# A change to a kernel

A Trainium2 kernel in raw Bass. Each change is traced through the code before it is run; then its result is given, and at the end why.

## The inputs

From the reference program:

~~~python
D_MODEL = 1024
BATCH = 1
SEQ = 256
DEPTH = 1
N_HEADS = 8
HEAD_DIM = 64
ATTN_WIDTH = N_HEADS * HEAD_DIM
ATTN_SCALE = HEAD_DIM ** -0.5
IDX_HEADS = 8
IDX_DIM = 64
IDX_SCALE = (IDX_HEADS ** -0.5) * (IDX_DIM ** -0.5)
TOPK_MAX = 256
Q_BLOCK = 128
CONV_CH = 512
CONV_WIDTH = 31
N_BRANCH = 2
N_BUCKETS = 32
MAX_DISTANCE = 128
N_EXPERTS = 32
TOP_K_EXPERTS = 4
D_EXPERT = 1024
SWIGLU_LIMIT = 7.0
SWIGLU_ALPHA = 1.702
PLE_DIM = 256
LN_EPS = 1e-5
DEEPNORM_ALPHA = (2 * DEPTH) ** 0.25
DEEPNORM_BETA = (8 * DEPTH) ** -0.25
IN_SPLITS = [ATTN_WIDTH, ATTN_WIDTH, ATTN_WIDTH, IDX_HEADS * IDX_DIM, IDX_DIM, IDX_HEADS,
             2 * CONV_CH, D_MODEL, D_MODEL]
IN_COLS = sum(IN_SPLITS)
kernel_name = "hybrid_dsa_conformer_moe_block"
_drawn_inputs = setup_inputs
def setup_inputs(seed: int = 0) -> dict:
    key = jax.random.key(seed)
    ks = jax.random.split(key, 26)
    f32 = jnp.float32
    def nrm(k, shape, fan_in, scale=1.0):
        return jax.random.normal(k, shape, f32) * (scale * fan_in ** -0.5)
    def small(k, shape, s=0.02):
        return jax.random.normal(k, shape, f32) * s
    L = DEPTH
    return {
        "x": jax.random.normal(ks[0], (BATCH, SEQ, D_MODEL), f32),
        "p": jax.random.normal(ks[1], (DEPTH, BATCH, SEQ, PLE_DIM), f32),
        "w_in": nrm(ks[2], (L, D_MODEL, IN_COLS), D_MODEL),
        "b_in": small(ks[3], (L, IN_COLS)),
        "w_o_attn": nrm(ks[4], (L, ATTN_WIDTH, D_MODEL), ATTN_WIDTH),
        "w_dw": nrm(ks[5], (L, CONV_WIDTH, CONV_CH), CONV_WIDTH),
        "b_dw": small(ks[6], (L, CONV_CH)),
        "conv_ln_g": 1.0 + small(ks[7], (L, CONV_CH)),
        "conv_ln_b": small(ks[8], (L, CONV_CH)),
        "w_o_conv": nrm(ks[9], (L, CONV_CH, D_MODEL), CONV_CH),
        "w_out": nrm(ks[10], (L, D_MODEL, D_MODEL), D_MODEL, DEEPNORM_BETA),
        "ln1_g": 1.0 + small(ks[11], (L, D_MODEL)),
        "ln1_b": small(ks[12], (L, D_MODEL)),
        "w_router": nrm(ks[13], (L, D_MODEL, N_EXPERTS), D_MODEL),
        "b_router": small(ks[14], (L, N_EXPERTS), 0.01),
        "w_gate_up": nrm(ks[15], (L, N_EXPERTS, D_MODEL, 2 * D_EXPERT), D_MODEL),
        "b_gate_up": small(ks[16], (L, N_EXPERTS, 2 * D_EXPERT)),
        "w_down": nrm(ks[17], (L, N_EXPERTS, D_EXPERT, D_MODEL), D_EXPERT, DEEPNORM_BETA),
        "b_down": small(ks[18], (L, N_EXPERTS, D_MODEL)),
        "w_ple_gate": nrm(ks[19], (L, D_MODEL, D_MODEL), D_MODEL),
        "w_ple_proj": nrm(ks[20], (L, PLE_DIM, D_MODEL), PLE_DIM, DEEPNORM_BETA),
        "ln2_g": 1.0 + small(ks[21], (L, D_MODEL)),
        "ln2_b": small(ks[22], (L, D_MODEL)),
        "rel_bias": small(ks[23], (N_BUCKETS, N_HEADS), 0.5),
    }
def setup_inputs(seed=0):
    import zlib
    import numpy as np
    out = dict(_drawn_inputs(seed))
    spreads = {}
    factors = {'b_dw': 3.281,
     'conv_ln_g': 4.217,
     'conv_ln_b': 4.547,
     'b_router': 3.382,
     'b_gate_up': 8.0,
     'b_down': 6.627,
     'ln2_g': 2.748,
     'ln2_b': 2.828}
    for name, (base, spread) in spreads.items():
        noise = np.random.default_rng([zlib.crc32(name.encode()), seed]).standard_normal(out[name].shape)
        drawn = base * np.exp(spread * noise) if base else spread * noise
        out[name] = __import__('jax').numpy.asarray(drawn.astype(out[name].dtype))
    for name, factor in factors.items():
        out[name] = (out[name] * factor).astype(out[name].dtype)
    return out
~~~

## The kernel

This version passes the check below. Parts that the changes do not touch are left out, as marked.

~~~python
import concourse.bass as bass
from concourse import mybir
from contextlib import ExitStack
import math
import numpy as np
D, S, P = 1024, 256, 128
NT = S // P
KD = D // P
H, HD = 8, 64
TOPK = min(256, S // 4)
IDX_SCALE = (8 ** -0.5) * (64 ** -0.5)
CW, CC = 31, 512
TAPS = 6
assert (CW - 1) % TAPS == 0
NB = 32
NE, TOPE = 32, 4
PD = 256
CAP = 64
WIDE = 2 * CAP
LIMIT, SW_ALPHA = 7.0, 1.702
EPS = 1e-5
ALPHA = 2 ** 0.25
NEG = -1.0e30
BELOW = -3.0e38
TAKEN = -3.4e38
NOT_THERE = 3.4e38
NMORE = (S - WIDE) // CAP
MORE = NMORE * NE
LIST = NT * P * TOPE // CAP
RANK = 3 * NE + LIST + 1
Q0, K0, V0, QI0 = 0, 512, 1024, 1536
KI0, WI0, CA0, CG0, GA0, GC0, IN_COLS = 2048, 2112, 2120, 2632, 3144, 4168, 5192
NS = 12
ES = 11
SLOT = 2048
PAIR = 2 * SLOT
FRONT = ([("in", QI0, 256), ("in", QI0 + 256, 256), ("in", KI0, 72)]
# ... lines 38 to 43 left out
NF = len(FRONT)
CPE = 6
TILES = ["qi"] * 4 + ["q"] * 4 + ["k"] * 4 + ["a", "a", "g", "g"] * 2 + ["ga"] * 8 + ["gc"] * 8
def rel_bucket_onehot():
    dist = (S - 1) - np.arange(S + P)
    d = np.maximum(dist, 1).astype(np.float32)
    large = 16 + (np.log(d / np.float32(16)) / np.float32(math.log(128 / 16)) * np.float32(16)).astype(np.int32)
    bucket = np.where(dist < 16, dist, np.minimum(large, NB - 1))
    return ((bucket[None, :] == np.arange(NB)[:, None]) & (dist >= 0)[None, :]).astype(np.float32)
def further_passes():
    return np.stack([np.repeat(WIDE + CAP * np.arange(NMORE), NE), np.tile(np.arange(NE), NMORE)], axis=1).astype(np.float32)
class Tally:
    def __init__(self, start=0):
        self.n = start
    def up(self, k=1):
        self.n += k
        return self.n
def program(nc, x, xT, pT, w_in, bT, bki, b_in, w_oa, w_oc, w_out, dwT, convT, ln1T, ln1g, ln1b, w_r, b_r,
            w_gu, bguT, w_dn, b_dn, w_pg, w_pp, ln2g, ln2b, relb, onehot, passes, out, table):
    F32, I32 = mybir.dt.float32, mybir.dt.int32
    ALU, ACT, AX = mybir.AluOpType, mybir.ActivationFunctionType, mybir.AxisListType
    ctx = ExitStack()
    with ctx:
        def sb(name, shape, dt=F32):
            return ctx.enter_context(nc.sbuf_tensor(name, shape, dt))
        def sem(name):
            return ctx.enter_context(nc.semaphore(name))
        ring = sb("ring", [P, NS, SLOT])
        arena = sb("arena", [P, 31575])
        bank = [ctx.enter_context(nc.psum_tensor(f"bank{i}", [P, 512], F32)) for i in range(8)]
        def view(at, n):
            return arena[:, at:at + n]
        x1 = view(0, 2048).rearrange("p (t d) -> p t d", t=NT)
        x_sb = x1
        SC = 2048
        U = CW - 1 + S
# ... lines 80 to 92 left out
        XT = view(SC, 1024).rearrange("p (k q c) -> p k q c", k=KD, q=2)
# ... lines 94 to 102 left out
        EX = 8192
# ... lines 104 to 110 left out
        def wiT_at(t):
            return wiT[:, t * P:(t + 1) * P]
# ... lines 113 to 123 left out
        NC = P // H
# ... lines 125 to 128 left out
        ident, upper, ones = view(o, P), view(o + 2 * P, P), view(o + 3 * P, P)
# ... lines 130 to 146 left out
        NEP = NE + 2
# ... lines 148 to 159 left out
        stats4 = view(o + 1895, 48).rearrange("p (t a b) -> p t a b", t=NT, a=4)
        assert o + 1943 + 512 <= 31575
        relb_sb = sb("relb_sb", [NB, H])
        wr_sb = sb("wr_sb", [P, KD, NE])
        sel = sb("sel", [P, 4 * CAP])[:, :].rearrange("p (t q c) -> p t q c", t=NT, q=2)
        ln1_col = sb("ln1_col", [P, 2 * KD])
        route_sum = sb("route_sum", [P, 2 * NE])
        route_bias = view(EX + 20224, KD * NE).rearrange("p (k e) -> p k e", k=KD)
        picked = sb("picked", [P, NT, NE])
        more = sb("more", [1, LIST + 1], I32)
        wide = sb("wide", [1, NE], I32)
        total = [[bank[2 * t + n] for n in range(2)] for t in range(NT)]
        gate_sum, up_sum, gate_turned, up_turned = bank[4], bank[5], bank[6], bank[7]
        e_in = [sem(f"expert_slot{i}_in") for i in range(ES)]
        more_out = sem("more_out")
        arrived = [sem(f"slot{i}_arrived") for i in range(NS)]
        chunk_used = sem("chunk_used")
        small_in, late_in = sem("small_in"), sem("late_in")
        xT_in, x_in = [sem(f"xT_in{i}") for i in range(4)], sem("x_in")
        first_in = [sem(f"first_in{i}") for i in range(4)]
        warm_ready, no_index = sem("warm_ready"), sem("no_index")
        relb_in, relb_copied = sem("relb_in"), sem("relb_copied")
        tab_out, bias_in, ln_in = sem("tab_out"), sem("bias_in"), sem("ln_in")
        bias_masked = sem("bias_masked")
        consts = sem("consts")
        pool_chain = sem("pool_chain")
        v_chain = sem("v_chain")
        tile_done, tile_out = sem("tile_done"), sem("tile_out")
        wi_done, wi_out, ki_out, wiT_out = sem("wi_done"), sem("wi_out"), sem("ki_out"), sem("wiT_out")
        dots_done, relu_out, relu_used = sem("dots_done"), sem("relu_out"), sem("relu_used")
        score_masked = sem("score_masked")
# ... lines 191 to 233 left out
        def wslot(i):
            return ring[:, i % NS, :]
        def w_view(i):
            what, _, n = FRONT[i]
            kt = 4 if what in ("oa", "oc") else KD
            return wslot(i)[:, 0:kt * n].rearrange("p (k c) -> p k c", k=kt)
        src = {"in": w_in, "oa": w_oa, "oc": w_oc, "out": w_out}
        def wait_chunk(eng, i):
            eng.wait_ge(arrived[i % NS], 16 * (i // NS + (i % NS > 0)))
        def front_used(i):
            what, c0, n = FRONT[i]
            if c0 == KI0:
                return wi_done, 1
            if c0 in (V0, V0 + 256) and what == "in":
                return v_done, 2 + 2 * (c0 > V0)
            if what == "in":
                return tile_done, 2 * sum(w == "in" and b != KI0 and not V0 <= b < QI0 for w, b, _ in FRONT[:i + 1])
            if what == "out":
                return mix_done, 2 + c0 // 256
            return y_done, 4 * (i - FRONT.index(("oa", 0, 512)) + 1)
        PP_E = NE - 4
        PP = PP_E * CPE
        NG = NE * CPE + 1
        NMP = NG + 2
        slots, turn_of, slot_no, last_in, filled = list(range(ES)), [0] * ES, [], [], []
        for n in range(NMP + CPE):
            i = slots.pop(0)
            last_in.append(max([m for m in range(n) if slot_no[m] == i], default=-1))
            turn_of[i] += 1
            slot_no.append(i)
            filled.append(16 * turn_of[i])
            if n != PP:
                slots.append(i)
        def slot_of(n):
            i = slot_no[n]
            if i >= NS // 2:
                return extra[i - NS // 2]
            i = 2 * (((NF + 1) // 2 + i) % (NS // 2))
            return ring[:, i:i + 2, :].rearrange("p a d -> p (a d)")
        def load_no(e, c):
            return e * CPE + c + (1 if e >= PP_E else 0)
        def pair_source(e, c):
            if c < 4:
                return w_gu[bass.ds(e, 1), c * 256:(c + 1) * 256, :].rearrange("e (p r) d -> p (e r d)", r=2)
            return w_dn[bass.ds(e, 1), (c - 4) * 512:(c - 3) * 512, :].rearrange("e (p r) d -> p (e r d)", r=4)
        def load_pair(sp, n, e, c):
            sp.dma_start(slot_of(n), pair_source(e, c)).then_inc(e_in[slot_no[n]], 16)
        def pair_read(n):
            e, c = divmod(n - (1 if n > PP else 0), CPE)
            if c == 3:
                return gu_done, 2 * e + 2
            if c == CPE - 1:
                return d_done, 3 * e + 2
            return chunk_used, e * (CPE - 2) + (c + 1 if c < 4 else c)
        lng2, lnb2 = slot_of(NG - 2)[:, 0:D], slot_of(NG - 2)[:, D:2 * D]
        wpp = slot_of(PP)[:, 0:2 * D].rearrange("p (k d) -> p k d", k=2)
        pple = slot_of(PP)[:, 2 * D:4 * D].rearrange("p (t d) -> p t d", t=NT)
        h_sb = slot_of(NG - 1)[:, 0:2 * D].rearrange("p (t d) -> p t d", t=NT)
        hT = slot_of(NG - 1)[:, 2 * D:4 * D].rearrange("p (k t) -> p k t", k=KD)
        x1_rows = x1.rearrange("p t (c m r) -> p t c r m", c=4, r=2)
        h_rows = h_sb.rearrange("p t (c m r) -> p t c r m", c=2, r=4)
        def pg_view(k, j):
            return slot_of(NG + k // 4)[:, (k % 4) * D + j * 256:(k % 4) * D + (j + 1) * 256]
        def mix_bank(t, j):
            if t == 0:
                return bank[4 + j // 2][:, (j % 2) * 256:(j % 2) * 256 + 256]
            return bank[(6, 7, 2, 3)[j]][:, 0:256]
        def turn_bank(t, j):
            return bank[((0, 1, 4, 5), (4, 5, 4, 5))[t][j]]
        def gate_bank(t, j):
            return bank[4 * t + j][:, 0:256]
        def gather(pe, b=4, ks=range(KD)):
            for k in ks:
                for t in range(NT):
                    mm = pe.matmul(bank[b + k // 4][:, (k % 4) * P:(k % 4 + 1) * P], x1_rows[:, t, k // 2, k % 2, :],
                                   sel[:, t, :, :], start=(t == 0), stop=(t == NT - 1))
                if k % 4 == 3:
                    mm.then_inc(gath_done, 1)
        def first_gather(pe, t, ks):
            for k in ks:
                if t == 1 and k % 4 == 0:
                    pe.wait_ge(x1_ready, 3 + k // 4)
                mm = pe.matmul(bank[2 - 2 * t + k // 4][:, (k % 4) * P:(k % 4 + 1) * P], x1_rows[:, t, k // 2, k % 2, :],
                               sel[:, t, :, :], start=True, stop=True)
                if k % 4 == 3:
                    mm.then_inc((gath_first, gath_done)[t], 1)
        def turn_gates(pe, of):
            for t in range(NT):
                mm = pe.transpose(up_turned[:, t * P:(t + 1) * P], of[:, t].rearrange("p h c -> p (h c)"), ident)
            return mm
        def product(pe, to, rows, w, first, last):
            for half in range(2):
                mm = pe.matmul(to[half * CAP:(half + 1) * CAP, :], rows, w[:, half * 512:(half + 1) * 512],
                               start=first, stop=last)
            return mm
        def turn(pe, rows, to):
            blocks = rows.rearrange("p (m r) -> p r m", r=4)
            for j in range(4):
                mm = pe.transpose(to[:, j * P:(j + 1) * P], blocks[:, j, :], ident)
            return mm
        def down_rows(a, i, r):
            at = r * P + i * CAP
            return a[:, at:at + CAP]
        def combine(pe, q, first=False, last=False, done=None):
            for t in range(NT):
                for n in range(2):
                    a = n * CAP
                    mm = pe.matmul(total[t][n][:, :], G2[a:a + CAP, q, t * P:(t + 1) * P], ysb[a:a + CAP, :],
                                   start=first, stop=last)
                    if done is not None:
                        mm.then_inc(done, 1)
            return mm
        def bias_of(e, g, f, n):
            at = g * 8 + f
            return bgu[:, bass.ds(e, 1), at:at + n].rearrange("p e f -> p (e f)").unsqueeze(2).to_broadcast([P, n, CAP])
        def by_bias(a, n):
            return a.rearrange("p (f c) -> p f c", f=n)
        def swiglu(v, e, b, of_gate, of_up, to, two, n=None):
# ... lines 352 to 360 left out
            for j in range(2):
# ... lines 362 to 369 left out
                else:
                    i.then_inc(selb_ready, 3)
                    v.wait_ge(selb_ready, (e if n is None else n) * 3 + 3)
                nc.vector.tensor_scalar(up[:, at], up[:, at], LIMIT, -LIMIT, ALU.min, ALU.max
                                        ).then_inc(sw_step, 1 if j else 1 + skip)
                v.wait_ge(sw_step, r * 6 + 3 + 2 * j)
                v.wait_ge(sig_in, r + 1)
# ... lines 377 to 381 left out
        def sigmoid(a, e, b, two):
            r = e * 2 + b
            a.wait_ge(sig_in, r + 1)
            a.activation(sg, gt, ACT.Sigmoid, scale=SW_ALPHA).then_inc(sig_out, 1 if two else 2)
        def one_hot(v, first):
            nc.vector.tensor_tensor(sel[:, :, :, :],
                                    iota_c[:, 0:CAP].unsqueeze(1).unsqueeze(1).to_broadcast([P, NT, 2, CAP]),
                                    slot1[:, :, bass.ds(first, 2)].unsqueeze(3).to_broadcast([P, NT, 2, CAP]),
                                    ALU.is_equal).then_inc(sel_ready, 1)
        def first_one_hot(v, t, done):
            nc.vector.tensor_tensor(sel[:, t, :, :], iota_c[:, 0:CAP].unsqueeze(1).to_broadcast([P, 2, CAP]),
                                    slot1[:, t, 0:2].unsqueeze(2).to_broadcast([P, 2, CAP]),
                                    ALU.is_equal).then_inc(done, 1)
        def gates_by_slot(v, first, n0):
            v.wait_ge(sel_ready, n0)
            for q in range(2):
                for t in range(NT):
                    nc.vector.tensor_tensor(
                        selg[:, q, t, :, :], sel[:, t, q:q + 1, :].to_broadcast([P, 2, CAP]),
                        gate[:, t, bass.ds(first + q, 1)].unsqueeze(2).to_broadcast([P, 2, CAP]),
                        ALU.mult).then_inc(selg_ready if (q, t) == (1, 1) else selg_part, 1)
        def select(v, first, n0):
            one_hot(v, first)
            gates_by_slot(v, first, n0)
        def select_second(v, e, q):
# ... lines 407 to 413 left out
            for t in range(NT):
                nc.vector.tensor_tensor(
                    selg[:, q, t, :, :], sel_b[:, t, :].unsqueeze(1).to_broadcast([P, 2, CAP]),
                    gate[:, t, bass.ds(e, 1)].unsqueeze(2).to_broadcast([P, 2, CAP]),
                    ALU.mult).then_inc(selg_part if t == 0 else selb_ready, 1)
        def xt_out(a, n, b0=4):
            for b in range(2):
                a.wait_ge(gath_done, (n - 1) * 2 + (b + 1))
                a.activation(XT[:, 4 * b:4 * b + 4, :, :], bank[b0 + b][:, :].rearrange("p (k q c) -> p k q c", k=4, q=2),
                             ACT.Identity).then_inc(xt_half if b == 0 else xt_ready, 1)
        def read_flag(eng, flag, e):
            if e == 1:
                eng.wait_ge(more_out, 1)
            eng.reg_load(flag, wide[0:1, e:e + 1] if e < NE else more[0:1, LIST:LIST + 1])
        with nc.Block() as block:
            @block.sync
            def _(sp):
# ... lines 431 to 442 left out
                def early(n):
                    load_pair(sp, n, n // CPE, n % CPE)
                def into_ring(n):
                    for i in (NF + 2 * n - NS + 1, NF + 2 * n - NS + 2):
                        sp.wait_ge(*front_used(i if i < NF else i - NS))
                    early(n)
                into_ring(0)
# ... lines 450 to 467 left out
                for n in range(ES, NG):
                    sp.wait_ge(*pair_read(last_in[n]))
                    if n == PP:
                        sp.dma_start(wpp, w_pp.rearrange("(k p) d -> p k d", p=P)).then_inc(e_in[slot_no[n]], 16)
                    else:
                        load_pair(sp, n, *divmod(n - (1 if n > PP else 0), CPE))
                for m in range(2):
                    n = NG + m
                    sp.wait_ge(*pair_read(last_in[n]))
                    sp.dma_start(slot_of(n), w_pg[m * 512:(m + 1) * 512, :].rearrange("(p r) d -> p (r d)", r=4)
                                 ).then_inc(e_in[slot_no[n]], 16)
                sp.wait_ge(*pair_read(NG - 2))
                sp.dma_start(lng2, ln2g.partition_broadcast(P)).then_inc(ln_in, 16)
# ... lines 481 to 495 left out
            def _(g):
                n = Tally()
                g.memset(ident, 0.0).then_inc(pool_chain, 1)
                g.memset(upper, 1.0).then_inc(pool_chain, 1)
                g.memset(u_sb[:, :, 0:CW - 1], 0.0).then_inc(consts, 1)
# ... lines 501 to 505 left out
                g.iota(iota_c, [[1, WIDE]], base=1, channel_multiplier=0,
                       allow_small_or_imprecise_dtypes=True).then_inc(consts, 1)
                g.iota(iota_e, [[1, NE]], base=0, channel_multiplier=0,
                       allow_small_or_imprecise_dtypes=True).then_inc(consts, 1)
                g.wait_ge(pool_chain, 2)
                g.affine_select(out=ident, in_=ident, compare_op=ALU.not_equal, fill=1.0, base=0,
# ... lines 512 to 533 left out
            def _(pe):
                tiles = Tally()
                def two(i, lo=0):
                    wait_chunk(pe, i)
                    for j in range(2):
                        n = tiles.n
                        if n >= 4:
                            pe.wait_ge(tile_out, n - 3)
                        w = w_view(i)
                        for k in range(KD):
                            mm = pe.matmul(bank[n % 4][:, lo:S], w[:, k, j * P:(j + 1) * P], xT_sb[:, k, lo:S],
                                           start=(k == 0), stop=(k == KD - 1))
                        mm.then_inc(tile_done, 1)
                        tiles.up()
# ... lines 548 to 561 left out
                pe.wait_ge(relb_copied, 1)
                pe.matmul(bank[7][:, 0:S + P], relb_copies, oneh_sb[:, :], start=True, stop=True).then_inc(tab_done, 1)
                two(1, TOPK)
                wait_chunk(pe, 2)
# ... lines 566 to 579 left out
                def dots(g):
# ... lines 581 to 588 left out
                    for h in (g, g + 1):
                        a = (h % 2) * 64
                        pe.matmul(bank[4 + h % 4][:, P:3 * P], qiT[a:a + 64, h // 2, P:S], kiT[a:a + 64, 0:S],
                                  start=True, stop=True).then_inc(dots_done, 1)
                dots(0)
                dots(2)
# ... lines 595 to 609 left out
                for g in range(0, H, 2):
# ... lines 611 to 618 left out
                    for h in (g, g + 1):
                        a = (h % 2) * 64
                        pe.matmul(bank[4 + h % 4][:, P:3 * P], qT[a:a + 64, h // 2, P:S], kT[a:a + 64, h // 2, :],
                                  start=True, stop=True).then_inc(lg_done, 1)
                for i in range(10, 17):
                    two(i)
                def turn_probs(h):
                    if h >= 2:
                        pe.wait_ge(pt_out, h - 1)
                    for j, at in enumerate((0, P, 2 * P)):
                        mm = pe.transpose(bank[4 + h % 2][:, j * P:(j + 1) * P], logit[:, h, at:at + P], ident)
                    mm.then_inc(pt_done, 1)
                def times_values(g):
                    pe.wait_ge(pt_out, g + 2)
                    for lo, t, first, last in ((0, 0, True, True), (P, 0, True, False), (S, 1, False, True)):
                        for h in (g, g + 1):
                            a, to = (h % 2) * 64, slice(min(lo, P), min(lo, P) + P)
                            mm = pe.matmul(bank[6][a:a + 64, to], v_sb[:, t, h * 64:h * 64 + 64],
                                           pT_h[:, h % 2, lo:lo + P], start=first, stop=last)
                            if lo == S:
                                mm.then_inc(pv_done, 1)
                pe.wait_ge(sums_ready, 2)
                pe.wait_ge(lg_out, 8)
                pe.matmul(bank[7][:, 0:2 * NE], ones, route_sum[:, :], start=True, stop=True).then_inc(sums_done, 1)
                pe.wait_ge(probs_ready, 2)
                for g in range(0, H, 2):
# ... lines 645 to 650 left out
                    if g == 4:
                        pe.wait_ge(conv_y, 1)
                        pe.matmul(bank[7][:, 0:S], ones, ch_sum, start=True, stop=True).then_inc(mean_done, 1)
                pe.wait_ge(sq_ready, 1)
                pe.wait_ge(mean_out, 1)
                pe.matmul(bank[7][:, 0:S], ones, ch_sum, start=True, stop=True).then_inc(var_done, 1)
                pe.wait_ge(attn_out, 4)
                pe.wait_ge(tile_out, 36)
                def project(i0, rhs, n0):
                    for c in range(8):
                        i = i0 + c // 4
                        if c % 4 == 0:
                            wait_chunk(pe, i)
                        n = n0 + c
                        if n >= 4:
                            pe.wait_ge(y_out, n - 3)
                        for k in range(4):
                            mm = pe.matmul(bank[n % 4][:, 0:S], w_view(i)[:, k, (c % 4) * P:(c % 4 + 1) * P],
                                           rhs[:, k, :], start=(k == 0), stop=(k == 3))
                        mm.then_inc(y_done, 1)
# ... lines 671 to 673 left out
                def mix(t, j, ks=range(KD)):
                    for k in ks:
                        if t == 0 and k == 0:
                            wait_chunk(pe, 25 + j)
                        if t == 0 and j == 0:
                            pe.wait_ge(merged_ready, k + 1)
                        mm = pe.matmul(mix_bank(t, j), merged[:, k, t * P:(t + 1) * P], w_view(25 + j)[:, k, :],
                                       start=(k == 0), stop=(k == KD - 1))
                    if k == KD - 1 and (t == 1 or j == 3):
                        mm.then_inc(mix_done, 1)
                def turn_res(t, j):
                    pe.wait_ge(res_ready, 4 * t + j + 1)
                    if t == 1:
                        pe.wait_ge(rt_out, 3 + j)
                    for k in range(2):
                        mm = pe.transpose(turn_bank(t, j)[:, k * P:(k + 1) * P],
                                          res[:, t, (2 * j + k) * P:(2 * j + k + 1) * P], ident)
                    mm.then_inc(rt_done, 1)
                def route(t, ks):
                    for k in ks:
                        if k % 2 == 0:
                            pe.wait_ge(rt_out, 4 * t + k // 2 + 1)
                        mm = pe.matmul(bank[t][:, 0:NE], resT[:, k, t * P:(t + 1) * P], wr_sb[:, k, :],
                                       start=(k == 0), stop=(k == KD - 1))
                    if k == KD - 1:
                        mm.then_inc(rl_done, 1)
# ... lines 700 to 712 left out
                pe.wait_ge(mask_ready, 1)
                pe.matmul(bank[6][:, 0:NE], upper, mask[:, 0, 0:NE], start=True, stop=True).then_inc(cum_done, 1)
                mix(1, 3, range(4, KD))
                def keep_clock(n):
                    for _ in range(n):
                        pe.matmul(bank[0][:, 0:S], ident, resT[:, 0, :], start=True, stop=True)
# ... lines 719 to 726 left out
                pe.wait_ge(mask_ready, 2)
                pe.matmul(bank[6][:, NE:2 * NE], upper, mask[:, 1, 0:NE], start=False, stop=True).then_inc(cum_done, 1)
                for t in range(NT):
                    pe.matmul(bank[4][0:1, 0:NE], ones[:, 0:1], mask[:, t, 0:NE], start=(t == 0), stop=(t == NT - 1))
# ... lines 731 to 744 left out
                def rank_further():
                    pe.matmul(bank[6][0:MORE, RANK:RANK + 1], upper[0:MORE, 0:MORE], need, start=True, stop=True
                              ).then_inc(rank_done, 1)
                def first_gates(done):
                    pe.wait_ge(selg_ready, 1)
                    turn_gates(pe, selg[:, 0]).then_inc(sgt_done, done)
                top = nc.cur_bb
                def list_further():
                    pe.wait_ge(more_ready, 2)
                    pe.matmul(bank[6][0:1, 3 * NE:3 * NE + LIST], expert_no, place, start=True, stop=True)
                    pe.matmul(bank[6][0:1, 3 * NE + LIST:3 * NE + LIST + 1], need, ones[0:MORE, 0:1], start=True,
                              stop=True).then_inc(list_done, 1)
                def pair(n):
                    pe.wait_ge(e_in[slot_no[n]], filled[n])
                    return slot_of(n)
                def use_gate_up(e, q, weights, wait_xt=False):
                    def part(k, g, w):
                        return product(pe, (gate_sum, up_sum)[g], XT[:, k, q, :], w[:, g * 1024:(g + 1) * 1024],
                                       k == 0, k == KD - 1)
                    for k in range(KD - 2):
                        if k % 2 == 0:
                            w = weights(k // 2)
                        if wait_xt and k == 2:
                            first_gather(pe, 1, range(4, KD))
                            rank_further()
                        if wait_xt and k % 4 == 0:
                            pe.wait_ge((xt_half, xt_ready)[k // 4], 1)
                        if wait_xt and k == 4:
                            first_gates(3)
                        at = slice(k % 2 * SLOT, (k % 2 + 1) * SLOT)
                        part(k, 0, w[:, at])
                        mm = part(k, 1, w[:, at])
                        if k % 2 == 1:
                            mm.then_inc(chunk_used, 1)
                    if wait_xt:
                        list_further()
                        pe.wait_ge(g2_out, 3)
                        turn_bias(up_turned)
                    w = weights(3)
                    for g in range(2):
                        part(KD - 2, g, w[:, 0:SLOT])
                        part(KD - 1, g, w[:, SLOT:PAIR]).then_inc(gu_done, 1)
                def use_gate_up_twice(e, q, weights):
                    for k in range(KD):
                        if k % 2 == 0:
                            pair_w = weights(k // 2)
                        w = pair_w[:, k % 2 * SLOT:(k % 2 + 1) * SLOT]
                        for g, to in enumerate((gate_turned, up_turned)):
                            product(pe, to, XT_b[:, k, :], w[:, g * 1024:(g + 1) * 1024], k == 0, k == KD - 1)
                        for g, to in enumerate((gate_sum, up_sum)):
                            mm = product(pe, to, XT[:, k, q, :], w[:, g * 1024:(g + 1) * 1024], k == 0, k == KD - 1)
                            if k == KD - 1:
                                mm.then_inc(gu_done, 1)
                        if k in (1, 3, 5):
                            mm.then_inc(chunk_used, 1)
                def use_down(e, weights):
                    pe.wait_ge(sig_in, e * 2 + 2)
                    for i in range(2):
                        w = weights(4 + i)
                        for r in range(4):
                            if i == 0 and r % 2 == 0:
                                pe.wait_ge(act_ready, e * 4 + (1 + r // 2))
                            mm = product(pe, gate_turned, down_rows(act, i, r), w[:, r * 1024:(r + 1) * 1024],
                                         (i, r) == (0, 0), (i, r) == (1, 3))
                        if i == 0:
                            mm.then_inc(chunk_used, 1)
                    mm.then_inc(d_done, 3)
                def use_down_twice(e, weights):
                    if e % 2 == 1 and e < NE - 1:
                        pe.wait_ge(xt_ready, e // 2 + 2)
                    pe.wait_ge(act_ready, 4 * e + 2)
                    for i in range(2):
# ... lines 817 to 827 left out
                        if i == 0:
                            mm.then_inc(chunk_used, 1)
                def rows_of(e, q, last=False, done=None):
                    pe.wait_ge(rows_out, e * 2 + 2)
                    combine(pe, q, last=last, done=done)
                def next_gather(e):
                    pe.wait_ge(sel_ready, e // 2 + 2)
                    gather(pe)
                def before(e):
                    if e == 0:
                        pe.wait_ge(bias_rows, 32)
                        pe.wait_ge(bias_ready, 1)
                        combine(pe, 1, first=True)
                    else:
                        rows_of(e - 1, 1 - e % 2)
                def turn_bias(to):
                    pe.wait_ge(bias_gates, 1)
                    for t in range(NT):
                        mm = pe.transpose(to[:, t * P:(t + 1) * P], gate_rows[:, t, :], ident)
                    mm.then_inc(bias_turned, 1)
                def embed(e):
                    t = (e - PP_E) // 2
                    if t == 0:
                        pe.wait_ge(ple_in, 16)
                        pair(PP)
                    for j, to in enumerate((gate_sum, up_sum)):
                        for k in range(2):
                            mm = pe.matmul(to[:, :], pT_sb[:, k, t * P:(t + 1) * P], wpp[:, k, j * 512:(j + 1) * 512],
                                           start=(k == 0), stop=(k == 1))
                        mm.then_inc(pple_done, 1)
                def embedded(e):
                    if e > PP_E and e % 2 == 1:
                        pe.wait_ge(pple_out, 2 * ((e - PP_E) // 2 + 1))
                def one_round(e):
                    q = e % 2
                    weights = lambda c: pair(load_no(e, c))
                    if e:
                        turn_gates(pe, selg[:, q]).then_inc(sgt_done, 3)
                    embedded(e)
                    use_gate_up(e, q, weights, e == 0)
                    for j, (rows, to) in enumerate(((h_gate, gate_turned), (h_up, up_turned))):
                        pe.wait_ge(h_out, 4 * e + 1 + j)
                        if j:
                            pe.wait_ge(g2_out, 3 * e + 3)
                            if e == 0:
                                pe.wait_ge(bias_ready, 1)
                        elif e:
                            pe.wait_ge(rows_out, 2 * e)
                        else:
                            pe.wait_ge(more_out, 1)
                        turn(pe, rows, to).then_inc(t_done, 1 + 2 * j)
                    read_flag(pe, flag, e + 1)
                    before(e)
                    if q == 1 and e < NE - 1:
                        next_gather(e)
                    if e in (PP_E, PP_E + 2):
                        embed(e)
                    use_down(e, weights)
                def two_rounds(e):
                    q = e % 2
                    weights = lambda c: pair(load_no(e, c))
                    if e:
                        turn_gates(pe, selg[:, q]).then_inc(sgt_done, 1)
                    else:
                        first_gather(pe, 1, range(4, KD))
                        first_gates(1)
                    embedded(e)
                    if e == 0:
                        rank_further()
                        list_further()
                        pe.wait_ge(more_out, 1)
                        turn_bias(gate_turned)
                        pe.wait_ge(xt_ready, 1)
                    pe.wait_ge(selb_ready, 3 * e + 1)
                    for k in range(KD):
                        for t in range(NT):
                            mm = pe.matmul(gate_sum[:, k * CAP:(k + 1) * CAP], x1_rows[:, t, k // 2, k % 2, :],
                                           sel_b[:, t, :], start=(t == 0), stop=(t == NT - 1))
                    mm.then_inc(sgt_done, 1)
                    pe.wait_ge(g2_out, 3 * e + 2)
                    if e:
                        pe.wait_ge(rows_out, 2 * e)
                    else:
                        pe.wait_ge(bias_ready, 1)
                    use_gate_up_twice(e, q, weights)
                    read_flag(pe, flag, e + 1)
                    for j, (rows, to) in enumerate(((h_gate, gate_sum), (h_up, up_sum))):
                        pe.wait_ge(h_out, 4 * e + 1 + j)
                        turn(pe, rows, to).then_inc(t_done, 1)
                        if j == 0:
                            before(e)
                    for j, (rows, to) in enumerate(((h_gate, gate_turned), (h_up, up_turned))):
                        pe.wait_ge(h_out, 4 * e + 3 + j)
                        turn(pe, rows, to).then_inc(t_done, 1)
                    pe.wait_ge(t_read, 2 * e + 1)
                    pe.wait_ge(selb_ready, 3 * e + 3)
                    for t in range(NT):
                        mm = pe.transpose(gate_sum[:, t * P:(t + 1) * P],
                                          selg[:, q, t].rearrange("p h c -> p (h c)"), ident)
                    mm.then_inc(sgt_done, 1)
                    if q == 1 and e < NE - 1:
                        pe.wait_ge(g2_out, 3 * e + 3)
                        next_gather(e)
                    use_down_twice(e, weights)
                    pe.wait_ge(rows_out, 2 * e + 1)
                    pe.wait_ge(g2_out, 3 * e + 3)
                    combine(pe, 1 - q).then_inc(d_done, 1)
                    pe.wait_ge(rows_out, 2 * e + 2)
                    if e in (PP_E, PP_E + 2):
                        embed(e)
# ... lines 938 to 976 left out
                with pe.Fori(0, n_more) as r:
                    e = r + NE
                    def weights(c):
                        n = NMP + c
                        pe.wait_ge(e_in[slot_no[n]], r * 16 + filled[n])
                        return slot_of(n)
                    pe.wait_ge(sel_ready, r + (NE // 2 + 1))
# ... lines 984 to 995 left out
                for t in range(NT):
                    for n in range(2):
                        pe.matmul(total[t][n][:, :], ident, gate[:, 0, NE:NE + 1].to_broadcast([P, 512]),
                                  start=False, stop=True).then_inc(comb_done, 1)
                pe.br("pe_last")
                nc.switch_bb("pe_end", parent=top)
            @block.scalar
            def _(a):
# ... lines 1004 to 1022 left out
                def evac(dst, func, bias, scale=1.0, lo=0):
                    n = cnt.n
                    a.wait_ge(tile_done, n + 1)
                    a.activation(dst, bank[n % 4][:, lo:S], func, bias=bias, scale=scale).then_inc(tile_out, 1)
                    cnt.up()
# ... lines 1028 to 1062 left out
                def conv_pair(c):
                    for j in range(2):
                        evac(cy[:, 2 * c + j, :], ACT.Identity, bT_sb[:, 12 + 2 * c + j:13 + 2 * c + j])
                    for j in range(2):
                        evac(cg[:, 2 * c + j, :], ACT.Sigmoid, bT_sb[:, 16 + 2 * c + j:17 + 2 * c + j])
# ... lines 1068 to 1093 left out
                def root(t):
                    a.wait_ge(var1, t + 1)
                    a.activation(rstd[:, t:t + 1], mv[:, t, 1:2], ACT.Sqrt, bias=epsc).then_inc(std1, 1)
                def turned(t, j):
                    a.wait_ge(rt_done, 4 * t + j + 1)
                    a.activation(resT[:, 2 * j:2 * j + 2, t * P:(t + 1) * P],
                                 turn_bank(t, j)[:, 0:2 * P].rearrange("p (k t) -> p k t", k=2), ACT.Identity
                                 ).then_inc(rt_out, 1)
# ... lines 1102 to 1115 left out
                flag = a.alloc_register("act_two_rounds")
                def gates_out(e, q, of, to, skip):
                    a.wait_ge(sgt_done, e * 3 + to)
                    a.activation(G2[:, q, :], of[:, 0:S], ACT.Identity).then_inc(g2_out, 1 + skip)
                def sums_out(e):
                    for j, (rows, of) in enumerate(((h_gate, gate_sum), (h_up, up_sum))):
                        a.wait_ge(gu_done, e * 2 + (1 + j))
                        a.activation(rows, of[:, :], ACT.Identity).then_inc(h_out, 1 + 2 * j)
                def rows_from(of, to):
                    a.activation(ysb, of[:, :], ACT.Identity).then_inc(rows_out, to)
                def next_gathered(e):
                    if e % 2 == 1 and e < NE - 1:
                        xt_out(a, e // 2 + 2)
                def bias_out(of):
                    a.wait_ge(bias_turned, 1)
                    a.activation(G2[:, 1, :], of[:, 0:S], ACT.Identity).then_inc(bias_ready, 1)
                def embedded(e):
                    if e in (PP_E, PP_E + 2):
                        t = (e - PP_E) // 2
                        for j, of in enumerate((gate_sum, up_sum)):
                            a.wait_ge(pple_done, 2 * t + j + 1)
                            a.activation(pple[:, t, j * 512:(j + 1) * 512], of[:, :], ACT.Identity).then_inc(pple_out, 1)
                def one_round(e):
                    gates_out(e, e % 2, up_turned, 3, 2)
                    if e == 0:
                        bias_out(up_turned)
                    sums_out(e)
                    read_flag(a, flag, e + 1)
                    sigmoid(a, e, 0, False)
                    next_gathered(e)
                    embedded(e)
                    a.wait_ge(d_done, 3 * e + 3)
                    rows_from(gate_turned, 2)
                def two_rounds(e):
                    q = e % 2
                    gates_out(e, q, up_turned, 1, 0)
                    if e == 0:
                        bias_out(gate_turned)
                    a.wait_ge(sgt_done, 3 * e + 2)
                    a.activation(XT_b, gate_sum[:, :].rearrange("p (k c) -> p k c", k=KD), ACT.Identity
                                 ).then_inc(g2_out, 1)
                    for j, (rows, of) in enumerate(((h_gate, gate_sum), (h_up, up_sum))):
                        a.wait_ge(gu_done, 2 * e + 1 + j)
                        a.activation(rows, of[:, :], ACT.Identity).then_inc(h_out, 1)
                    read_flag(a, flag, e + 1)
                    for j, (rows, of) in enumerate(((h_gate, gate_turned), (h_up, up_turned))):
                        a.wait_ge(t_done, 4 * e + 1 + j)
                        a.activation(rows, of[:, :], ACT.Identity).then_inc(h_out, 1)
                    sigmoid(a, e, 0, True)
                    gates_out(e, 1 - q, gate_sum, 3, 0)
                    next_gathered(e)
                    sigmoid(a, e, 1, True)
                    a.wait_ge(d_done, 3 * e + 1)
                    rows_from(gate_turned, 1)
                    a.wait_ge(d_done, 3 * e + 3)
                    rows_from(up_sum, 1)
                    embedded(e)
# ... lines 1173 to 1210 left out
            def _(v):
# ... lines 1212 to 1284 left out
                for half in range(2):
# ... lines 1286 to 1303 left out
                    if half == 0:
# ... lines 1305 to 1307 left out
                        for t, (lo, n) in enumerate(((0, P), (P, S))):
                            nc.vector.tensor_tensor(logit[:, :, lo:lo + n], logit[:, :, lo:lo + n],
                                                    ssum[:, t, :].unsqueeze(2).to_broadcast([P, H, n]), ALU.mult
                                                    ).then_inc(probs_ready, 1)
                def sum_channels(of, done):
                    nc.vector.tensor_tensor(ch_pair, of[:, 0:2, :], of[:, 2:4, :], ALU.add).then_inc(v_chain, 1)
                    v.wait_ge(v_chain, c.up())
                    nc.vector.tensor_tensor(ch_sum, ch_pair[:, 0, :], ch_pair[:, 1, :], ALU.add).then_inc(done, 1)
# ... lines 1316 to 1329 left out
                def merge(n):
                    v.wait_ge(y_done, n + 1)
                    b = bank[n % 4][:, 0:S]
                    if n < 8:
                        nc.vector.tensor_tensor(merged[:, n, :], b, sga[:, n, :], ALU.mult).then_inc(y_out, 1)
                    else:
                        m = n - 8
                        nc.vector.tensor_tensor(sgc[:, m, :], b, sgc[:, m, :], ALU.mult).then_inc(y_out, 1)
                        v.wait_ge(y_out, n + 1)
                        nc.vector.tensor_tensor(merged[:, m, :], merged[:, m, :], sgc[:, m, :], ALU.add
                                                ).then_inc(merged_ready, 1)
# ... lines 1341 to 1358 left out
                def residual(t, j):
                    at = slice(j * 256, (j + 1) * 256)
                    v.wait_ge(mix_done, 1 if t == 0 else 2 + j)
                    nc.vector.scalar_tensor_tensor(res[:, t, at], x_sb[:, t, at], ALPHA, mix_bank(t, j),
                                                   ALU.mult, ALU.add).then_inc(res_ready, 1)
                    v.wait_ge(res_ready, 4 * t + j + 1)
                    nc.vector.bn_stats(stats4[:, t, j, :], res[:, t, at]).then_inc(v_chain, 1)
                    c.up()
                def moments(t):
                    v.wait_ge(v_chain, c.n)
                    nc.vector.bn_aggr(mv[:, t, :], stats4[:, t, :, :]).then_inc(var1, 1)
                    v.wait_ge(var1, t + 1)
                    v.wait_ge(ln_in, 32)
                def scale(t, j):
                    at = slice(j * 512, (j + 1) * 512)
                    nc.vector.scalar_tensor_tensor(x1[:, t, at], res[:, t, at], mv[:, t, 0:1], lng1[:, at],
                                                   ALU.subtract, ALU.mult).then_inc(v_chain, 1)
                    c.up()
                def one_over(t):
                    v.wait_ge(std1, t + 1)
                    nc.vector.reciprocal(rstd[:, t:t + 1], rstd[:, t:t + 1]).then_inc(v_chain, 1)
                    v.wait_ge(v_chain, c.up())
                def shift(t, j):
                    at = slice(j * 512, (j + 1) * 512)
                    v.wait_ge(v_chain, c.n)
                    nc.vector.scalar_tensor_tensor(x1[:, t, at], x1[:, t, at], rstd[:, t:t + 1], lnb1[:, at],
                                                   ALU.mult, ALU.add).then_inc(x1_ready, 1)
# ... lines 1386 to 1401 left out
                def late_shift(t):
                    nc.vector.tensor_scalar(rl[:, t, :], rl[:, t, :], top8[:, t, 0:1], None, ALU.subtract
                                            ).then_inc(rl_shift, 1)
# ... lines 1405 to 1417 left out
                def slots(t):
                    nc.vector.scalar_tensor_tensor(slot1[:, t, 0:NE], bank[6][:, t * NE:(t + 1) * NE], 1.0,
                                                   mask[:, t, 0:NE], ALU.add, ALU.mult).then_inc(v_chain, 1)
                    v.wait_ge(v_chain, c.up())
# ... lines 1422 to 1472 left out
                def next_pair(e):
                    if e % 2 == 1 and e < NE - 1:
                        v.wait_ge(sgt_done, 3 * e + 3)
                        select(v, e + 1, e // 2 + 2)
                def list_out():
                    v.wait_ge(list_done, 1)
                    nc.vector.tensor_copy(more[:, :], bank[6][0:1, 3 * NE:3 * NE + LIST + 1]).then_inc(more_out, 1)
                def one_round(e):
                    next_pair(e)
                    if e == 0:
                        list_out()
                    read_flag(v, flag, e + 1)
                    swiglu(v, e, 0, gate_turned, up_turned, act, False)
                def two_rounds(e):
                    if e == 0:
                        list_out()
                    select_second(v, e, e % 2)
                    read_flag(v, flag, e + 1)
                    swiglu(v, e, 0, gate_sum, up_sum, act, True)
                    next_pair(e)
                    swiglu(v, e, 1, gate_turned, up_turned, act_b, True)
# ... lines 1494 to 1554 left out
_INS = ["x", "xT", "pT", "w_in", "bT", "bki", "b_in", "w_oa", "w_oc", "w_out", "dwT", "convT", "ln1T", "ln1g", "ln1b", "w_r",
        "b_r", "w_gu", "bguT", "w_dn", "b_dn", "w_pg", "w_pp", "ln2g", "ln2b", "relb", "onehot", "passes"]
def kernel(x, p, w_in, b_in, w_o_attn, w_dw, b_dw, conv_ln_g, conv_ln_b, w_o_conv, w_out, ln1_g, ln1_b,
# ... lines 1558 to 1562 left out
    def rows(a):
        return _np.asarray(a).reshape(-1, P).T
# ... lines 1565 to 1582 left out
    for name in _INS:
        a = _np.ascontiguousarray(given[name])
        arrays[f"in_{name}"] = a
        args.append(nc.dram_tensor(f"in_{name}", a.shape, _mybir.dt.from_np(a.dtype), kind="ExternalInput").ap())
    out = nc.dram_tensor("out_0", (S, D), _mybir.dt.float32, kind="ExternalOutput").ap()
    table = nc.dram_tensor("bias_table", (P, H, S + P), _mybir.dt.float32, kind="Internal").ap()
# ... lines 1589 to 1592 left out
~~~

## The check

Each version is built for the chip and then run in the instruction-level simulator with its race detector on. The run must end, and the outputs must be finite and agree with the reference within bounds. A version can fail by a data race, a semaphore race, a deadlock, NaN or inf, wrong values, a read of memory that it has not written, or a refusal by the build. The simulator fills memory that was never written with NaN and refuses most reads of bytes that still belong to an earlier tile. The race detector takes semaphore waits and drains, with what follows from them, as order. Queue order serves between TensorE's matmuls and transposes, except in the row-tile case below; on another engine it does not order a compute instruction's write after an earlier compute instruction's read, whatever the distance. It also counts as data races, when nothing orders them, two engines on one PSUM bank and 32-partition quadrant, reads included; two matmuls from different row tiles of one tiling mode into one bank and quadrant; and two Pool instructions in which different Q7 cores both read or both write the same 16 partitions, the cores being counted from each operand's start partition. A wait on an engine's compute instruction covers its earlier compute instructions. Most reads of SBUF or PSUM bytes last written under another tensor's name are refused, padding included.

## Change 1, to the kernel above

~~~diff
--- before.py
+++ after.py
@@ -172,6 +172,7 @@
         gate_sum, up_sum, gate_turned, up_turned = bank[4], bank[5], bank[6], bank[7]
         e_in = [sem(f"expert_slot{i}_in") for i in range(ES)]
         more_out = sem("more_out")
+        last_up_in = sem("last_up_in")
         arrived = [sem(f"slot{i}_arrived") for i in range(NS)]
         chunk_used = sem("chunk_used")
         small_in, late_in = sem("small_in"), sem("late_in")
@@ -255,6 +256,7 @@
         PP = PP_E * CPE
         NG = NE * CPE + 1
         NMP = NG + 2
+        LAST = NE * CPE - 2
         slots, turn_of, slot_no, last_in, filled = list(range(ES)), [0] * ES, [], [], []
         for n in range(NMP + CPE):
             i = slots.pop(0)
@@ -277,6 +279,12 @@
                 return w_gu[bass.ds(e, 1), c * 256:(c + 1) * 256, :].rearrange("e (p r) d -> p (e r d)", r=2)
             return w_dn[bass.ds(e, 1), (c - 4) * 512:(c - 3) * 512, :].rearrange("e (p r) d -> p (e r d)", r=4)
         def load_pair(sp, n, e, c):
+            if n == LAST:
+                to = slot_of(n).rearrange("p (r d) -> p r d", r=2)
+                of = w_gu[bass.ds(e, 1), c * 256:(c + 1) * 256, :].rearrange("e (p r) d -> p (e r) d", r=2)
+                sp.dma_start(to[:, :, 0:1024], of[:, :, 0:1024]).then_inc(e_in[slot_no[n]], 16)
+                sp.dma_start(to[:, :, 1024:2048], of[:, :, 1024:2048]).then_inc(last_up_in, 16)
+                return
             sp.dma_start(slot_of(n), pair_source(e, c)).then_inc(e_in[slot_no[n]], 16)
         def pair_read(n):
             e, c = divmod(n - (1 if n > PP else 0), CPE)
@@ -757,7 +765,7 @@
                 def pair(n):
                     pe.wait_ge(e_in[slot_no[n]], filled[n])
                     return slot_of(n)
-                def use_gate_up(e, q, weights, wait_xt=False):
+                def use_gate_up(e, q, weights, wait_xt=False, halved=False):
                     def part(k, g, w):
                         return product(pe, (gate_sum, up_sum)[g], XT[:, k, q, :], w[:, g * 1024:(g + 1) * 1024],
                                        k == 0, k == KD - 1)
@@ -782,12 +790,16 @@
                         turn_bias(up_turned)
                     w = weights(3)
                     for g in range(2):
+                        if g and halved:
+                            pe.wait_ge(last_up_in, 16)
                         part(KD - 2, g, w[:, 0:SLOT])
                         part(KD - 1, g, w[:, SLOT:PAIR]).then_inc(gu_done, 1)
                 def use_gate_up_twice(e, q, weights):
                     for k in range(KD):
                         if k % 2 == 0:
                             pair_w = weights(k // 2)
+                            if e == NE - 1 and k == KD - 2:
+                                pe.wait_ge(last_up_in, 16)
                         w = pair_w[:, k % 2 * SLOT:(k % 2 + 1) * SLOT]
                         for g, to in enumerate((gate_turned, up_turned)):
                             product(pe, to, XT_b[:, k, :], w[:, g * 1024:(g + 1) * 1024], k == 0, k == KD - 1)
@@ -864,7 +876,7 @@
                     if e:
                         turn_gates(pe, selg[:, q]).then_inc(sgt_done, 3)
                     embedded(e)
-                    use_gate_up(e, q, weights, e == 0)
+                    use_gate_up(e, q, weights, e == 0, e == NE - 1)
                     for j, (rows, to) in enumerate(((h_gate, gate_turned), (h_up, up_turned))):
                         pe.wait_ge(h_out, 4 * e + 1 + j)
                         if j:
@@ -883,6 +895,9 @@
                     if e in (PP_E, PP_E + 2):
                         embed(e)
                     use_down(e, weights)
+                def keep_busy(n):
+                    for _ in range(n):
+                        pe.matmul(up_sum[:, 0:S], ident, x1[:, 0, 0:S], start=True, stop=True)
                 def two_rounds(e):
                     q = e % 2
                     weights = lambda c: pair(load_no(e, c))
@@ -898,12 +913,16 @@
                         pe.wait_ge(more_out, 1)
                         turn_bias(gate_turned)
                         pe.wait_ge(xt_ready, 1)
+                    keep_busy(1)
                     pe.wait_ge(selb_ready, 3 * e + 1)
                     for k in range(KD):
+                        if k % 2:
+                            keep_busy(1)
                         for t in range(NT):
                             mm = pe.matmul(gate_sum[:, k * CAP:(k + 1) * CAP], x1_rows[:, t, k // 2, k % 2, :],
                                            sel_b[:, t, :], start=(t == 0), stop=(t == NT - 1))
                     mm.then_inc(sgt_done, 1)
+                    keep_busy(2)
                     pe.wait_ge(g2_out, 3 * e + 2)
                     if e:
                         pe.wait_ge(rows_out, 2 * e)
~~~

### Trace

1. The diff in order.
- A semaphore `last_up_in` is added.
- `LAST = NE * CPE - 2` is added.
- `load_pair` splits load `LAST` into two DMAs over column halves, one on `e_in[slot_no[n]]` and one on `last_up_in`.
- `use_gate_up` gains `halved`, with a wait on `last_up_in` before the up half of the last two k.
- `use_gate_up_twice` gains the same wait at `e == NE - 1 and k == KD - 2`.
- `one_round` passes `e == NE - 1`.
- `keep_busy(n)` is added: a matmul from `ident` and `x1[:, 0, 0:S]` into `up_sum`, bank 5, columns 0 to 255.
- `two_rounds` calls it once before the `selb_ready` wait, once before each odd k of the sel_b gather, and twice after the gather.

2. Which load is `LAST`? 32*6-2 = 190. `PP_E` is 28 and `PP` is 168, so `load_no(31, 3)` = 186+3+1 = 190. The SP loop passes `divmod(190 - 1, 6)` = (31, 3). That is the last gate/up chunk of expert 31, the one taken by `weights(3)`. NG = 193 and NMP = 195, so the loads of the further passes are numbered 195 to 200 and never equal 190.

3. Do the two DMAs fill the same bytes as before? The old source put rows 2p and 2p+1 of the chunk, 2048 wide each, in partition p's 4096 columns. The new destination is `"p (r d) -> p r d"` with r=2, and the source `"e (p r) d -> p (e r) d"` is [128, 2, 2048]. Columns 0:1024 go to slot columns 0:1024 and 2048:3072; columns 1024:2048 go to 1024:2048 and 3072:4096. Dim 0 remains the partitions and each run is 4 KiB, so the DMA form is legal. Together they cover the slot exactly.

4. Does each reader wait for its half? In `use_gate_up`, g=0 reads `w[:, 0:1024]` of each 2048 block, thus slot columns 0:1024 and 2048:3072, after `e_in` reaches `filled[190]`. g=1 reads the other columns after `pe.wait_ge(last_up_in, 16)`. The gate DMA alone still adds 16 to the slot's semaphore, so every later `filled` value stands. `last_up_in` has one writer and is awaited at its full 16; the Trainium skill's page on DMA says only the full 16 means all data landed. In the twice form, k = 6 waits for both halves before any product, and k = 7 follows it. Either branch of expert 31 has its wait.

5. Can either half be written too early, or overwritten too early? The SP wait `pair_read(last_in[190])` precedes both DMAs. After slot 168 leaves the rotation the period is 10, so 190 follows 180, and 200 follows 190. The pair's read mark is c = 3: `gu_done` at 2*31+2 = 64. The 64th increment sits on the up matmul of k = 7, which follows the `last_up_in` wait, so any load that waits on that mark comes after both landings and reads. `lng2` uses load 191, `h_sb` 192 and `wpp` 168, all other slots.

6. Are the operands of `keep_busy` legal and written? `ident` is [128,128] and the moving operand is 256 fp32 columns, within one bank. `x1` token tile 0 is already read whole by the first gather for t = 0; expert gathers keep reading x1 through `x1_rows` in this same function. K is 128, so no row tiles of one mode meet in bank 5. `combine` uses 64-row tiles, but into banks 0 to 3.

7. Does it destroy live data in bank 5? Within `two_rounds` the sel_b gather accumulates in `gate_sum`, bank 4. A start in bank 5 clears bits only there: by the Trainium skill's page on PSUM, the zero region is one 2 KiB bank and the quadrants written. Next, `use_gate_up_twice` writes `up_sum` with start at k = 0 on both 64-partition halves, clearing their quadrants, so the dummy values never join a sum. The ACT read into `XT_b` is of bank 4, and gate transposes sit in bank 7: no bank is shared.

8. Is every earlier reader of bank 5 finished before the first `keep_busy(1)`? After `two_rounds(e-1)`, ACT reads `up_sum` in `rows_from(up_sum, 1)`; PE ends with `pe.wait_ge(rows_out, 2*e + 2)`. After `one_round(e-1)`, ACT's `sums_out` read is awaited by `h_out, 4*e+1+j` with j = 1: the second increment is 3, so 4e+2 is met only after it. For e = 29 and 31, `embedded(e)` waits `pple_out` 2 and 4, before the dummy.

9. At e = 0? `turned` reads of bank 5 end under `rt_out` 8, which `route(1, ...)` awaits. The first gather uses banks 0 to 3, `turn_bias(gate_turned)` bank 6. `xt_ready` and `more_out` are awaited before `keep_busy(1)`. Some preceding lines on bank 5 are left out.

10. The hardest pair: odd `one_round(e-1)`, then even `two_rounds(e)`. For e-1 = 1, `next_gather` fills banks 4 and 5; ACT's `xt_out` reads bank 5 and raises `xt_ready` to 2. `use_down` awaits `sig_in` and `act_ready`, neither of them after `xt_out`. The new dummy comes before `selb_ready`. What orders it? The printed `one_round(2)` reads `XT` straight after `turn_gates`, and starts bank 4, with no `xt_ready` or `selg_ready` wait inside it although both are needed. Those waits must therefore sit in the left-out driver that chooses between the rounds. If common to both branches, the `xt_ready` wait orders the dummy too; if placed only on the one-round branch, it would not. The printed lines do not settle which.

11. After two odd rounds in the twice form, `pe.wait_ge(xt_ready, e // 2 + 2)` in `use_down_twice` closes the same pair. Mid gather, for k = 3 or 7, no other engine holds bank 5, since the next ACT read of it waits for `gu_done`. The two last dummies precede the products in queue order, which serves on TensorE here. The `g2_out` wait is unaffected.

12. Weighing. The split load's reads are closed by the `e_in` and `last_up_in` waits. The riskiest new access is the dummy write to bank 5 against ACT's `xt_out` after an odd single round. Its closing line would be the driver's wait for XT, which the passing single-round path needs and which most simply stands before the branch. No printed line shows a fault. The forecast is a pass, with a bank race as the remaining risk.

Verdict before the run: it passes the check (chance of passing: 77 in 100).

### Result

The version passed the check. It also gave the right result on a Trainium2 chip.

## Why change 1 passed

A near version failed with a semaphore race:

~~~text
SemaphoreRace: PE (I-4179) waits for semaphore $105 expert_slot5_in >= 288, which can be met by SP (I-491) (incremented it to 288) and also by SP (I-492) (incremented it to 304): on hardware the wait may pass after either.
~~~

From that version to this one:

~~~diff
--- before.py
+++ after.py
@@ -173,4 +173,5 @@
         e_in = [sem(f"expert_slot{i}_in") for i in range(ES)]
         more_out = sem("more_out")
+        last_up_in = sem("last_up_in")
         arrived = [sem(f"slot{i}_arrived") for i in range(NS)]
         chunk_used = sem("chunk_used")
@@ -261,5 +262,5 @@
             i = slots.pop(0)
             last_in.append(max([m for m in range(n) if slot_no[m] == i], default=-1))
-            turn_of[i] += 2 if n == LAST else 1
+            turn_of[i] += 1
             slot_no.append(i)
             filled.append(16 * turn_of[i])
@@ -282,7 +283,6 @@
                 to = slot_of(n).rearrange("p (r d) -> p r d", r=2)
                 of = w_gu[bass.ds(e, 1), c * 256:(c + 1) * 256, :].rearrange("e (p r) d -> p (e r) d", r=2)
-                for g in range(2):
-                    sp.dma_start(to[:, :, g * 1024:(g + 1) * 1024], of[:, :, g * 1024:(g + 1) * 1024]
-                                 ).then_inc(e_in[slot_no[n]], 16)
+                sp.dma_start(to[:, :, 0:1024], of[:, :, 0:1024]).then_inc(e_in[slot_no[n]], 16)
+                sp.dma_start(to[:, :, 1024:2048], of[:, :, 1024:2048]).then_inc(last_up_in, 16)
                 return
             sp.dma_start(slot_of(n), pair_source(e, c)).then_inc(e_in[slot_no[n]], 16)
@@ -789,8 +789,8 @@
                         pe.wait_ge(g2_out, 3)
                         turn_bias(up_turned)
-                    w = slot_of(LAST) if halved else weights(3)
+                    w = weights(3)
                     for g in range(2):
-                        if halved:
-                            pe.wait_ge(e_in[slot_no[LAST]], filled[LAST] - 16 * (1 - g))
+                        if g and halved:
+                            pe.wait_ge(last_up_in, 16)
                         part(KD - 2, g, w[:, 0:SLOT])
                         part(KD - 1, g, w[:, SLOT:PAIR]).then_inc(gu_done, 1)
@@ -799,4 +799,6 @@
                         if k % 2 == 0:
                             pair_w = weights(k // 2)
+                            if e == NE - 1 and k == KD - 2:
+                                pe.wait_ge(last_up_in, 16)
                         w = pair_w[:, k % 2 * SLOT:(k % 2 + 1) * SLOT]
                         for g, to in enumerate((gate_turned, up_turned)):
~~~

The change could most easily have broken at the count of the split load's two DMAs. Load 190 goes out as two transfers that finish independently, and the gate half is to be used before the up half lands. Here each half has its own count: the gate DMA adds 16 to `e_in[slot_no[n]]`, the up DMA adds 16 to `last_up_in`. `weights(3)` waits for the first; `pe.wait_ge(last_up_in, 16)` stands before the up products of k = 6 and 7 in `use_gate_up` and before k = 6 in `use_gate_up_twice`.

In the near version both DMAs raised one semaphore, with `turn_of[i] += 2 if n == LAST else 1`, and the gate half waited for `filled[LAST] - 16 * (1 - g)`. The message shows that wait: PE needs `expert_slot5_in >= 288`, which SP's I-491 (to 288) or I-492 (to 304) can meet. The sixteen increments may be a mixture of both transfers, so 288 does not prove that the gate half landed. The deciding rule is in the Trainium skill's DMA page: one semaphore per in-flight slot, since a later DMA's early engine completions can fill the count. The message states the same ambiguity. The near version was not run on a chip.

The trace in hindsight. The forecast was right. Step 4 decided it: "`last_up_in` has one writer and is awaited at its full 16". Steps 2, 3 and 5 recount correctly: load 190, slot mate 180 before and 200 after, `gu_done` 64.

The banks in step 9 are right too: `gate_turned` is `bank[6]`, and "The first gather uses banks 0 to 3" holds, as `bank[2 - 2 * t + k // 4]` gives 2, 3 and 0, 1.

Steps 9 and 10 rested on left-out lines; step 10 guessed at the driver's wait for `XT`. The pass, in simulator and on the chip, shows no failure from `keep_busy` in the runs made; whether those runs entered `two_rounds` at an even e after an odd `one_round` is not shown.

To carry over. When one DMA is split so that its first half can be consumed early, check that each half in flight raises its own semaphore, and that every branch reading the second half waits for that one too.
